# A change to a kernel

A Trainium2 kernel in Tile for eight cores. Each change is traced through the code before it is run; then its result is given, and at the end why.

## The inputs

From the reference program:

~~~python
D_MODEL = 4096
BATCH = 1
SEQ = 256
DEPTH = 1
CTX_LEN = 256
GRID_W = 64
MIX_WIDTH = D_MODEL
RET_WIDTH = MIX_WIDTH // 2
CONV_WIDTH = MIX_WIDTH - RET_WIDTH
RET_HEADS = 8
RET_HEAD_DIM = RET_WIDTH // RET_HEADS
RET_CHUNK = 128
CONV_KERNEL = 31
ROPE_BASE = 10000.0
NORM_EPS = 1e-6
IN_COLS = 4 * RET_WIDTH + 3 * CONV_WIDTH
kernel_name = "hymba_retention_conformer_dit_block"
_drawn_inputs = setup_float32
def setup_float32(seed: int = 0) -> dict:
    key = jax.random.key(0)
    ks = jax.random.split(key, 18)
    f32 = jnp.float32
    nrm = lambda k, s: jax.random.normal(k, s, f32)
    base_decay = jnp.log1p(-(2.0 ** (-5.0 - jnp.arange(RET_HEADS, dtype=f32))))
    return {
        "x": nrm(ks[0], (BATCH, SEQ, D_MODEL)),
        "c": nrm(ks[1], (BATCH, D_MODEL)),
        "ctx": nrm(ks[2], (BATCH, CTX_LEN, D_MODEL)),
        "c_ctx": nrm(ks[3], (D_MODEL,)),
        "ada_w": nrm(ks[4], (DEPTH, D_MODEL, 3 * D_MODEL)) * (0.5 * D_MODEL ** -0.5),
        "ada_b": 0.01 * nrm(ks[5], (DEPTH, 3 * D_MODEL)),
        "pre_norm_g": 1.0 + 0.05 * nrm(ks[6], (DEPTH, D_MODEL)),
        "post_norm_g": 1.0 + 0.05 * nrm(ks[7], (DEPTH, D_MODEL)),
        "w_in": nrm(ks[8], (DEPTH, D_MODEL, IN_COLS)) * (D_MODEL ** -0.5),
        "ret_log_decay_fwd": base_decay[None, :] * (1.0 + 0.1 * nrm(ks[9], (DEPTH, RET_HEADS))),
        "ret_log_decay_bwd": base_decay[None, :] * (1.0 + 0.1 * nrm(ks[10], (DEPTH, RET_HEADS))),
        "ret_gn_g": 1.0 + 0.05 * nrm(ks[11], (DEPTH, RET_WIDTH)),
        "conv_dw_w": nrm(ks[12], (DEPTH, CONV_KERNEL, CONV_WIDTH)) * (CONV_KERNEL ** -0.5),
        "conv_dw_b": 0.01 * nrm(ks[13], (DEPTH, CONV_WIDTH)),
        "conv_ln_g": 1.0 + 0.05 * nrm(ks[14], (DEPTH, CONV_WIDTH)),
        "conv_ln_b": 0.01 * nrm(ks[15], (DEPTH, CONV_WIDTH)),
        "w_out": nrm(ks[16], (DEPTH, MIX_WIDTH, D_MODEL)) * (MIX_WIDTH ** -0.5),
    }
def setup_float32(seed=0):
    import zlib
    import numpy as np
    out = dict(_drawn_inputs(seed))
    spreads = {}
    factors = {'ada_b': 4.012,
     'post_norm_g': 3.779,
     'ret_gn_g': 4.552,
     'conv_dw_b': 8.0,
     'conv_ln_g': 6.079,
     'conv_ln_b': 61.407}
    for name, (base, spread) in spreads.items():
        noise = np.random.default_rng([zlib.crc32(name.encode()), seed]).standard_normal(out[name].shape)
        drawn = base * np.exp(spread * noise) if base else spread * noise
        out[name] = __import__('jax').numpy.asarray(drawn.astype(out[name].dtype))
    for name, factor in factors.items():
        out[name] = (out[name] * factor).astype(out[name].dtype)
    return out
def setup_inputs():
    return {k: jnp.asarray(v).astype(jnp.bfloat16) for k, v in setup_float32(0).items()}
~~~

## The kernel

This version passes the check below.

~~~python
import math
import ml_dtypes
import numpy as np
from concourse import bass, mybir
F32 = mybir.dt.float32
BF16 = mybir.dt.bfloat16
Alu = mybir.AluOpType
Act = mybir.ActivationFunctionType
EPS = 1e-6
GROUPS = [list(range(8))]
S8 = ("core_a", "core_b", "hbm")
C_PERM, C_COS, C_SIN = 0, 128, 640
C_N = 1152
C0_ID, C0_SELV, C0_SEL4 = 0, 128, 130
C0_N = 134
def input_shard_spec():
    return {
        "ret_log_decay_fwd": (None, S8),
        "ret_log_decay_bwd": (None, S8),
        "ret_gn_g": (None, S8),
        "conv_dw_w": (None, None, S8),
        "conv_dw_b": (None, S8),
        "conv_ln_g": (None, S8),
        "conv_ln_b": (None, S8),
        "c": (None, S8),
        "c_ctx": (S8,),
        "ada_w": (None, S8, None),
        "w_out": (None, None, S8),
        "post_norm_g": (None, S8),
    }
def _const_tables():
    z = np.zeros((128, C0_N), np.float32)
    z[:, C0_ID:C0_ID + 128] = np.eye(128)
    z[0:32, C0_SELV] = 1.0
    z[32:64, C0_SELV + 1] = 1.0
    for R in range(8):
        for g in range(2):
            z[2 * R + g, C0_SEL4 + g] = 1.0
    t = np.zeros((128, C_N), np.float32)
    for c in range(128):
        t[(c + 64) % 128, C_PERM + c] = 1.0
    tok = np.arange(256, dtype=np.float32)
    pos = [np.floor(tok / 64), tok % 64]
    inv = (10000.0 ** (-np.arange(64, dtype=np.float32) / 64)).astype(np.float32)
    for h in range(2):
        ang = inv[:, None] * pos[h][None, :]
        cs, sn = np.cos(ang), np.sin(ang)
        t[:, C_COS + 256 * h:C_COS + 256 * (h + 1)] = np.concatenate([cs, cs], 0)
        t[:, C_SIN + 256 * h:C_SIN + 256 * (h + 1)] = np.concatenate([-sn, sn], 0)
    return z.astype(ml_dtypes.bfloat16), t.astype(ml_dtypes.bfloat16)
def kernel(tc, ins, outs):
    from contextlib import ExitStack
    with ExitStack() as es:
        _body(tc, ins, outs, es)
def _body(tc, ins, outs, es):
    nc = tc.nc
    ve, ac, pe, gp, sy = nc.vector, nc.scalar, nc.tensor, nc.gpsimd, nc.sync
    out = outs[0]
    x = ins["x"][0].rearrange("(t p) (c r n) -> t p c r n", p=128, c=4, r=8)
    ctx = ins["ctx"][0].rearrange("(t p) (c r n) -> t p c r n", p=128, c=4, r=8)
    ada_w = ins["ada_w"][0].rearrange("(kt p) n -> p kt n", p=128)
    ada_b = ins["ada_b"][0]
    w_in = ins["w_in"][0].rearrange("(kt p) n -> p kt n", p=128)
    w_out = ins["w_out"][0].rearrange("(kt p) n -> p kt n", p=128)
    crow = ins["c"][0].rearrange("(r f) -> r f", f=128)
    ccrow = ins["c_ctx"].rearrange("(r f) -> r f", f=128)
    c0t, c1t = _const_tables()
    c0_d = nc.inline_tensor(c0t, name="consts_a")
    c1_d = nc.inline_tensor(c1t, name="consts_b")
    P = lambda name, bufs=1: es.enter_context(tc.tile_pool(name=name, bufs=bufs))
    pp = P("persist")
    blkp = P("blkp", 19)
    hp = P("hp", 4)
    ep = P("ep", 2)
    tmp = P("tmp", 2)
    latep = P("latep", 4)
    psA = es.enter_context(tc.psum_pool(name="psA", bufs=5))
    psB = es.enter_context(tc.psum_pool(name="psB", bufs=3))
    def T(shape, dt, name):
        return pp.tile(shape, dt, name=name)
    def L(shape, dt, name):
        return latep.tile(shape, dt, name=name, tag="l2k")
    def psb(shape, dt, name):
        return psB.tile(shape, dt, name=name, tag="psB")
    cst0 = T([128, C0_N], BF16, "cst0")
    ac.dma_start(cst0[:], c0_d[:, :])
    v2 = T([8, 128], BF16, "v2")
    vb = T([12, 128], BF16, "vb")
    ac.dma_start(v2[0:4, :], crow)
    ac.dma_start(v2[4:8, :], ccrow)
    DEPTH = 4
    issued, gates = [], []
    def after(ld, ins):
        tc.add_manual_dep(ld.ins, ins.ins.name,
                          mybir.DependencyInfo(mybir.DependencyClass.Sync, mybir.DependencyReason.DATA))
    def bulk(ld):
        if len(issued) >= DEPTH:
            after(ld, issued[-DEPTH])
        for g in gates:
            after(ld, g)
        gates.clear()
        issued.append(ld)
    def blk(view, eng=sy):
        t = blkp.tile([128, 2048], BF16, name="blk", tag="blk")
        a = view.shape[1]
        v = t[:].rearrange("p (a b) -> p a b", a=a)
        for i in range(2):
            s = slice(i * a // 2, (i + 1) * a // 2)
            bulk(eng.dma_start(v[:, s], view[:, s]))
        return v
    def load_ada(c, t, h, eng=sy):
        base = 4096 * t + 1024 * c + 512 * h
        return blk(ada_w[:, :, base:base + 512], eng)
    def load_w(j, kb):
        W[j, kb] = blk(w_in[:, 8 * kb:8 * kb + 8, bass.ds(pid[0] * 256 + 2048 * j, 256)])
    W, ada, pid = {}, {}, []
    xs = T([128, 4, 512], BF16, "xs")
    def load_x(src, g0):
        for t in range(2):
            ld = sy.dma_start(xs[:, g0 + t, :].rearrange("p (c r n) -> p c r n", c=4, r=1), src[t][:, :, bass.ds(pid[0], 1), :])
            if g0 and gates:
                after(ld, gates[0])
    ada[0] = {}
    for h in range(2):
        ada[0][0, h] = load_ada(0, 0, h)
        if h == 0:
            pid.append(sy.partition_id())
            load_x(x, 0)
    brow = ada_b.rearrange("(t c r f) -> t c r f", t=3, c=4, r=8)
    for t in range(2):
        sy.dma_start(vb[4 * t:4 + 4 * t, :].rearrange("c (r f) -> c r f", r=1), brow[t][:, bass.ds(pid[0], 1), :])
    sy.dma_start(vb[8:12, :].rearrange("c (r f) -> c r f", r=1),
                 ins["pre_norm_g"][0].rearrange("(c r f) -> c r f", c=4, r=8)[:, bass.ds(pid[0], 1), :])
    for h in range(2):
        ada[0][1, h] = load_ada(0, 1, h)
    ORD0 = (4, 1, 2, 5, 6, 3, 0)
    ORD = (1, 2, 4, 5, 6, 3, 0)
    load_w(4, 0)
    cst = T([128, C_N], BF16, "cst")
    v3 = T([35, 256], BF16, "v3")
    lgr = T([1, 2], BF16, "lgr")
    gbp = T([1, 1024], BF16, "gbp")
    xo = T([128, 2, 512], BF16, "xo")
    ident = cst0[:, C0_ID:C0_ID + 128]
    selv = cst0[:, C0_SELV:C0_SELV + 2]
    perm = cst[:, C_PERM:C_PERM + 128]
    cosT = cst[:, C_COS:C_COS + 512]
    sinT = cst[:, C_SIN:C_SIN + 512]
    H = [hp.tile([128, 8, 512], BF16, name="H", tag="h") for _ in range(4)]
    G = [T([64, 256], BF16, f"G{c}") for c in range(4)]
    sG2 = [T([16, 128], F32, f"sG2{v}") for v in range(2)]
    cc_cm = tc.collective(replica_groups=GROUPS, sems=14,
                          shared_outs=[g[:] for g in sG2] + [g[:] for g in G] + [h[:] for h in H])
    cc = cc_cm.__enter__()
    s_h = [cc.sems[0:2], cc.sems[11:13], cc.sems[2:4], (cc.sems[4], cc.sems[13])]
    s_ss = cc.sems[5:7]
    s_a = cc.sems[7:11]
    pv = psb([128, 8], BF16, "pv")
    pe.transpose(pv[:], v2[:], ident[0:8, 0:8])
    csM = T([128, 4, 32], BF16, "csM")
    ve.memset(csM[:], 0.0)
    ac.activation(csM[:, :, 0:2], pv[:].rearrange("p (v k) -> p k v", v=2), Act.Silu)
    bT = T([128, 12], F32, "bT")
    def bias_t():
        pvb = psb([128, 12], BF16, "pvb")
        pe.transpose(pvb[:], vb[:], ident[0:12, 0:12])
        ve.tensor_copy(bT[:], pvb[:])
        ve.tensor_scalar_add(bT[:, 4:8], bT[:, 4:8], 1.0)
    cf = T([128, C0_N], F32, "cf")
    ve.tensor_copy(cf[:], cst0[:])
    identf = cf[:, C0_ID:C0_ID + 128]
    mhalf = T([128, 2], F32, "mhalf")
    ve.memset(mhalf[:], -0.5)
    epst = T([128, 1], F32, "epst")
    ve.memset(epst[:], EPS)
    ones = T([128, 128], BF16, "ones")
    ve.memset(ones[:], 1.0)
    onesf = T([128, 128], F32, "onesf")
    ve.memset(onesf[:], 1.0)
    def stats(v):
        ss = tmp.tile([128, 2], F32, name="ss", tag="ss")
        for g in range(2):
            junk = tmp.tile([128, 512], BF16, name="junk", tag="qb")
            ac.activation(junk[:], xs[:, 2 * v + g, :], Act.Square, accum_out=ss[:, g:g + 1])
        pst2 = psb([2, 128], F32, "pst2")
        pe.matmul(pst2[:], lhsT=ss[:], rhs=identf, start=True, stop=True)
        sr2 = tmp.tile([2, 128], F32, name="sr2", tag="sr2")
        ac.copy(sr2[:], pst2[:])
        inc = cc.remote_dma_broadcast_einops(sG2[v][:], sr2[:], remote_sem=s_ss[v], repeat="R p f -> S (R p) f")
        cc.wait_inc(s_ss[v], inc, acquire=[sG2[v][:]])
    stats(0)
    warm = T([128, 1], F32, "warm")
    ac.activation(warm[:], epst[:], Act.Sqrt)
    last_e = [None]
    def ada_mm(c):
        E = ep.tile([128, 8, 2, 128], BF16, name="E", tag="E")
        for t, h in ((0, 0), (0, 1), (1, 0), (1, 1)):
            ps = psb([128, 4, 128], F32, "psada")
            for k in range(4):
                pe.matmul(ps[32 * k:32 * k + 32, :, :], lhsT=csM[:, k, :], rhs=ada[c][t, h][:, k, :],
                          start=True, stop=True, tile_position=(0, 32 * k))
            ve.tensor_copy(E[:, 4 * h:4 * h + 2, t, :], ps[:, 0:2, :])
            last_e[0] = ac.copy(E[:, 4 * h + 2:4 * h + 4, t, :], ps[:, 2:4, :])
        inc = 0
        Ev = E[:].rearrange("p s t q -> p s (t q)")
        for v in range(2):
            inc += cc.remote_dma_broadcast_einops(G[c][32 * v:32 * v + 32, :], Ev[v::32], remote_sem=s_a[c],
                                                  rearrange="R j S f -> S (R j) f")
        cc.wait_inc(s_a[c], inc, acquire=[G[c][:]])
    xT = T([128, 4, 512], BF16, "xT")
    def x_norm(v):
        p4 = psb([128, 2], F32, "p4")
        pe.matmul(p4[:], lhsT=sG2[v][:], rhs=cf[0:16, C0_SEL4:C0_SEL4 + 2], start=True, stop=True)
        rs4 = tmp.tile([128, 2], F32, name="rs4", tag="rs4")
        ac.activation(rs4[:], p4[:], Act.Sqrt, bias=epst[:], scale=1.0 / 4096)
        ve.reciprocal(rs4[:], rs4[:])
        for g in range(2):
            ve.tensor_scalar_mul(xs[:, 2 * v + g, :], xs[:, 2 * v + g, :], rs4[:, g:g + 1])
        ps = psb([128, 4, 256], BF16, "pstr")
        for c in range(4):
            for g in range(2):
                pe.transpose(ps[:, c, 128 * g:128 * g + 128], xs[:, 2 * v + g, 128 * c:128 * c + 128], ident)
        ve.tensor_copy(xT[:, 0, 256 * v:256 * v + 256], ps[:, 0, :])
        ac.copy(xT[:, 1:4, 256 * v:256 * v + 256], ps[:, 1:4, :])
    def fold(c):
        ps = psb([128, 2, 2], F32, "psfold")
        for t in range(2):
            pe.matmul(ps[:, t, :], lhsT=G[c][:, 128 * t:128 * t + 128], rhs=selv[0:64, :], start=True, stop=True)
        AS = T([128, 2, 2], F32, f"AS{c}")
        ve.tensor_scalar(AS[:, 1, :], ps[:, 1, :], bT[:, 4 + c:5 + c], bT[:, 8 + c:9 + c], Alu.add, Alu.mult)
        ve.tensor_scalar_add(AS[:, 0, :], ps[:, 0, :], bT[:, c:c + 1])
        hl = T([128, 512], BF16, f"hl{c}")
        def mod(v):
            s = slice(256 * v, 256 * v + 256)
            return ve.tensor_scalar(hl[:, s], xT[:, c, s], AS[:, 1, v:v + 1], AS[:, 0, v:v + 1], Alu.mult, Alu.add)
        def send(v):
            sm = s_h[c][v]
            s = slice(256 * v, 256 * v + 256)
            inc = cc.remote_dma_broadcast_einops(H[c][:, :, s], hl[:, s], remote_sem=sm, repeat="R p f -> S p R f")
            cc.wait_inc(sm, inc, acquire=[H[c][:, :, s]])
        if c:
            mod(0)
            send(0)
            mod(1)
            send(1)
        return mod, send
    acc = {g: T([128, 512], F32, f"acc{g}") for g in (0, 1, 2, 3, 4, 5, 6, "kc", "vc")}
    def proj(g, kb):
        j = {"kc": 1, "vc": 2}.get(g, g)
        c0 = 256 if g in ("kc", "vc") else 0
        ps = psA.tile([128, 512], F32, name="psp", tag="psA")
        wt, ht = W[j, kb], H[kb]
        for h in range(2):
            o = ps[:, 256 * h:256 * h + 256]
            for k in range(8):
                if j == 2:
                    pe.matmul(o, lhsT=ht[:, k, c0 + 128 * h:c0 + 128 * h + 128], rhs=wt[:, k, :], start=k == 0, stop=k == 7)
                else:
                    pe.matmul(o, lhsT=wt[:, k, 128 * h:128 * h + 128], rhs=ht[:, k, c0:c0 + 256], start=k == 0, stop=k == 7)
        return ps
    GORD0 = (4, 1, 2, "kc", "vc", 5, 6, 3, 0)
    GORD = (1, 2, "kc", "vc", 4, 5, 6, 3, 0)
    ada_mm(0)
    bias_t()
    gates.append(last_e[0])
    load_x(ctx, 2)
    x_norm(0)
    mod, send = fold(0)
    gates.append(mod(0))
    for j in ORD0[1:3]:
        load_w(j, 0)
    send(0)
    stats(1)
    x_norm(1)
    mod(1)
    send(1)
    def tables_a():
        pv3 = psb([128, 2, 36], BF16, "pv3")
        for b in range(2):
            pe.transpose(pv3[:, b, 0:35], v3[:, 128 * b:128 * (b + 1)], ident[0:35, 0:35])
        ve.tensor_copy(v3T[:], pv3[:, :, 0:35])
        ve.tensor_scalar_mul(wch[:], v3T[:, :, 0:31], 0.5)
        plg = psb([128, 2], F32, "plg")
        pe.matmul(plg[:], lhsT=ones[0:1, :], rhs=lgr[:], start=True, stop=True)
        ve.tensor_copy(lgf[:], plg[:])
    v3T = T([128, 2, 35], F32, "v3T")
    wch = T([128, 2, 31], BF16, "wch")
    lgf = T([128, 2], F32, "lgf")
    mask = T([128, 4, 256], F32, "mask")
    def tables_mask():
        ln16 = T([128, 1], F32, "ln16")
        ve.memset(ln16[:], -math.log(16.0))
        bfb = T([128, 2], F32, "bfb")
        ve.tensor_scalar(bfb[:], lgf[:], 256.0, -math.log(16.0), Alu.mult, Alu.add)
        nlgb = T([128, 1], F32, "nlgb")
        ve.tensor_scalar_mul(nlgb[:], lgf[:, 1:2], -1.0)
        D = T([128, 256], F32, "D")
        gp.iota(D[:], [[1, 256]], base=0, channel_multiplier=-1, allow_small_or_imprecise_dtypes=True)
        for jt in range(2):
            tt_ = lambda n: tmp.tile([128, 256], F32, name=n, tag="t1k")
            d, p1 = tt_("d"), tt_("p1")
            ve.tensor_scalar_add(d[:], D[:], -128.0 * jt)
            ve.tensor_scalar_max(p1[:], d[:], 0.0)
            ac.activation(mask[:, jt], p1[:], Act.Exp, bias=ln16[:], scale=lgf[:, 0:1])
            p2, e2 = tt_("p2"), tt_("e2")
            ve.tensor_scalar(p2[:], d[:], -1.0, 0.0, Alu.mult, Alu.max)
            ac.activation(e2[:], p2[:], Act.Exp, bias=ln16[:], scale=lgf[:, 1:2])
            ve.tensor_tensor(mask[:, jt], mask[:, jt], e2[:], Alu.add)
            ne, dd = tt_("ne"), tt_("dd")
            ve.tensor_scalar(ne[:], D[:], 128.0 * jt, 1.0 / 16.0, Alu.not_equal, Alu.mult)
            ve.tensor_tensor(mask[:, jt], mask[:, jt], ne[:], Alu.subtract)
            ve.tensor_scalar_add(dd[:], D[:], -128.0 * jt)
            ac.activation(mask[:, 2 + jt], dd[:], Act.Exp, bias=bfb[:, 0:1], scale=lgf[:, 0:1])
            e3 = tt_("e3")
            ac.activation(e3[:], dd[:], Act.Exp, bias=bfb[:, 1:2], scale=nlgb[:])
            ve.tensor_tensor(mask[:, 2 + jt], mask[:, 2 + jt], e3[:], Alu.add)
    dg = T([128, 2, 31, 128], BF16, "dg")
    def build_dg(b, i):
        s = slice(8 * i, min(31, 8 * i + 8))
        n = s.stop - s.start
        ve.tensor_tensor(dg[:, b, s], wch[:, b, s].unsqueeze(2).to_broadcast([128, n, 128]),
                         ident.unsqueeze(1).to_broadcast([128, n, 128]), Alu.mult)
    def store(g, kb, ps):
        if kb == 0:
            ac.copy(acc[g][:], ps[:])
        else:
            ve.tensor_tensor(acc[g][:], ps[:], acc[g][:], Alu.add)
    for kb in range(3):
        for i, g in enumerate(GORD if kb else GORD0):
            if i == 0:
                ada[kb + 1] = {}
                for t, h in ((0, 0), (0, 1), (1, 0), (1, 1)):
                    ada[kb + 1][t, h] = load_ada(kb + 1, t, h)
                for j in (ORD[2:] if kb else ORD0[3:]):
                    load_w(j, kb)
                if kb == 1:
                    after(sy.dma_start(cst[:], c1_d[:, :]), issued[-1])
                    sy.dma_start(v3[0:31, :], ins["conv_dw_w"][0])
                    sy.dma_start(v3[31:32, :], ins["conv_dw_b"][:, :])
                    sy.dma_start(v3[32:33, :], ins["conv_ln_g"][:, :])
                    sy.dma_start(v3[33:34, :], ins["conv_ln_b"][:, :])
                    sy.dma_start(v3[34:35, :], ins["ret_gn_g"][:, :])
                    sy.dma_start(lgr[:, 0:1], ins["ret_log_decay_fwd"][:, :])
                    sy.dma_start(lgr[:, 1:2], ins["ret_log_decay_bwd"][:, :])
                    sy.dma_start(gbp[:, 512:1024], ins["post_norm_g"][:, :])
                for j in (ORD[:2] if kb < 2 else (4, 5)):
                    load_w(j, kb + 1)
            store(g, kb, proj(g, kb))
            if i == (3 if kb else 4):
                ada_mm(kb + 1)
            if i == 5:
                fold(kb + 1)
            if kb == 1 and i == 6:
                tables_a()
            if kb == 2 and i == 4:
                tables_mask()
            if kb == 2 and i < 8:
                build_dg(i // 4, i % 4)
    for j in (6, 3, 0, 1, 2):
        load_w(j, 3)
    wo = {}
    def load_wo(b):
        wo[b] = blk(w_out[:, 4 * b:4 * b + 4, :])
    cc_cm.__exit__(None, None, None)
    sy.dma_start(gbp[:, 0:512], ada_b[bass.ds(pid[0] * 512 + 8192, 512)].unsqueeze(0))
    ld = sy.dma_start(xo[:], ins["x"][0].rearrange("(t p) n -> p t n", p=128)[:, :, bass.ds(pid[0] * 512, 512)])
    after(ld, issued[-1])
    stG = L([8, 512], F32, "stG")
    Gg = T([32, 512], BF16, "Gg")
    Mc = hp.tile([128, 8, 512], BF16, name="Mc", tag="h")
    Mr = hp.tile([128, 8, 2, 256], BF16, name="Mr", tag="h")
    cc_cm = tc.collective(replica_groups=GROUPS, sems=5, shared_outs=[stG[:], Gg[:], Mc[:], Mr[:]])
    cc = cc_cm.__enter__()
    def fin(g):
        return proj(g, 3)
    psa = fin(4)
    ve.tensor_tensor(acc[4][:], psa[:], acc[4][:], Alu.add)
    psb_ = fin(5)
    ve.tensor_tensor(acc[5][:], psb_[:], acc[5][:], Alu.add)
    ac.activation(acc[5][:], acc[5][:], Act.Tanh, scale=0.5)
    up = T([128, 2, 288], BF16, "up")
    ve.memset(up[:, :, 0:16], 0.0)
    ve.memset(up[:, :, 270:288], 0.0)
    for b in range(2):
        s = slice(256 * b, 256 * b + 256)
        ve.scalar_tensor_tensor(up[:, b, 15:271], acc[5][:, s], 1.0, acc[4][:, s], Alu.add, Alu.mult)
    for b in range(4, 6):
        load_wo(b)
    gblk = {}
    def load_gate(b):
        gblk[b] = blk(ada_w[:, :, 8192 + 512 * b:8192 + 512 * b + 512])
    ps6 = fin(6)
    ve.tensor_tensor(acc[6][:], ps6[:], acc[6][:], Alu.add)
    sgc = acc[6]
    ac.activation(sgc[:], acc[6][:], Act.Silu)
    pc = psA.tile([128, 512], F32, name="pc", tag="psA")
    for b in range(2):
        for t in range(31):
            pe.matmul(pc[:, 256 * b:256 * b + 256], lhsT=dg[:, b, t, :], rhs=up[:, b, t:t + 256], start=t == 0, stop=t == 30)
    yc = L([128, 2, 512], BF16, "yc")
    for b in range(2):
        s = slice(256 * b, 256 * b + 256)
        ac.activation(yc[:, 0, s], pc[:, s], Act.Identity, bias=v3T[:, b, 31:32])
        ac.activation(yc[:, 1, s], pc[:, s], Act.Square, bias=v3T[:, b, 31:32])
    ps3 = fin(3)
    ve.tensor_tensor(acc[3][:], ps3[:], acc[3][:], Alu.add)
    sgr = acc[3]
    ac.activation(sgr[:], acc[3][:], Act.Silu)
    pst = psb([1, 512], F32, "pst")
    for w in range(2):
        for b in range(2):
            pe.matmul(pst[:, 256 * w:256 * w + 256], lhsT=ones[:, 0:1], rhs=yc[:, w, 256 * b:256 * b + 256], start=b == 0, stop=b == 1)
    st1 = L([1, 512], F32, "st1")
    ac.copy(st1[:], pst[:])
    inc = cc.remote_dma_broadcast_einops(stG[:], st1[:], remote_sem=cc.sems[0], repeat="R p f -> S (R p) f")
    cc.wait_inc(cc.sems[0], inc, acquire=[stG[:]])
    for b in range(6, 8):
        load_wo(b)
    for b in range(8):
        load_gate(b)
    kT = T([128, 2, 512], BF16, "kT")
    vv = T([128, 2, 512], BF16, "vv")
    qT = T([128, 2, 256], BF16, "qT")
    def rope(ps, a, dst):
        qb = tmp.tile([128, 512], BF16, name="qb", tag="qb")
        ve.tensor_tensor(qb[:], ps[:], a[:], Alu.add)
        pr = psA.tile([128, 512], F32, name="pr", tag="psA")
        for h in range(2):
            pe.matmul(pr[:, 256 * h:256 * h + 256], lhsT=perm, rhs=qb[:, 256 * h:256 * h + 256], start=True, stop=True)
        t1 = tmp.tile([128, 512], BF16, name="t1", tag="qb")
        ve.tensor_tensor(t1[:], qb[:], cosT, Alu.mult)
        t2 = tmp.tile([128, 512], BF16, name="t2", tag="qb")
        ve.tensor_tensor(t2[:], pr[:], sinT, Alu.mult)
        ve.tensor_tensor(dst, t1[:].rearrange("p (h t) -> p h t", h=2), t2[:].rearrange("p (h t) -> p h t", h=2), Alu.add)
    Eg = [ep.tile([128, 8, 256], BF16, name="Eg", tag="E") for _ in range(2)]
    def gate_mm(b):
        psg = psb([128, 512], F32, "psg")
        for k in range(4):
            pe.matmul(psg[32 * k:32 * k + 32, :], lhsT=csM[:, k, :], rhs=gblk[b][:, k, :],
                      start=True, stop=True, tile_position=(0, 32 * k))
        for i in range(2):
            ac.copy(Eg[i][:, b, :], psg[:, 256 * i:256 * i + 256])
    rope(fin(0), acc[0], qT[:])
    gate_mm(0)
    gate_mm(1)
    rope(fin(1), acc[1], kT[:, :, 0:256])
    gate_mm(2)
    gate_mm(3)
    def meanvar(p, n, name):
        mv = T([128, 2, 2], F32, name + "mv")
        ve.tensor_scalar_mul(mv[:], p[:], 1.0 / n)
        var = T([128, 2], F32, name + "var")
        ve.tensor_tensor(var[:], mv[:, 0, :], mv[:, 0, :], Alu.mult)
        ve.tensor_tensor(var[:], mv[:, 1, :], var[:], Alu.subtract)
        ve.tensor_scalar(var[:], var[:], 0.0, EPS, Alu.max, Alu.add)
        gp.tensor_tensor(mv[:, 1, :], var[:], mhalf[:], Alu.pow)
        ve.tensor_tensor(mv[:, 0, :], mv[:, 0, :], mv[:, 1, :], Alu.mult)
        dia = L([128, 2, 2, 128], F32, name + "dia")
        rep = psb([128, 2, 256], F32, name + "rep")
        mv_gn[0] = mv
        return dia, rep
    mv_gn = [None]
    def replicate(dia, rep, mv, tt):
        for w in range(2):
            ve.tensor_scalar_mul(dia[:, tt, w, :], identf, mv[:, 1 - w, tt:tt + 1])
        pe.matmul(rep[:, :, 128 * tt:128 * tt + 128], lhsT=onesf[:], rhs=dia[:, tt], start=True, stop=True)
    bc2 = lambda t, w: t[:, w, :].unsqueeze(1).to_broadcast([128, 2, 256])
    h2 = lambda t: t[:].rearrange("p (h t) -> p h t", h=2)
    pstc = psb([128, 2, 2], F32, "pstc")
    for w in range(2):
        for tt in range(2):
            pe.matmul(pstc[:, w, tt:tt + 1], lhsT=stG[:, 256 * w + 128 * tt:256 * w + 128 * tt + 128], rhs=onesf[0:8, 0:1], start=True, stop=True)
    dia, rep = meanvar(pstc, 2048.0, "ln")
    for tt in range(2):
        replicate(dia, rep, mv_gn[0], tt)
    z = acc[4][:].rearrange("p (h t) -> p h t", h=2)
    ve.tensor_tensor(z, h2(yc[:, 0]), bc2(rep, 0), Alu.mult)
    ve.tensor_tensor(z, z, bc2(rep, 1), Alu.subtract)
    for b in range(2):
        ac.activation(z[:, b], z[:, b], Act.Silu, bias=v3T[:, b, 33:34], scale=v3T[:, b, 32:33])
    mixc = T([128, 512], BF16, "mixc")
    ve.tensor_tensor(h2(mixc), z, h2(sgc), Alu.mult)
    def gather_mix(M, m, sm):
        inc = cc.remote_dma_broadcast_einops(M[:], m[:], remote_sem=sm, repeat="R p f -> S p R f")
        cc.wait_inc(sm, inc, acquire=[M[:]])
    gather_mix(Mc, mixc, cc.sems[1])
    ps = fin("kc")
    ve.tensor_tensor(kT[:, :, 256:512], ps[:].rearrange("p (h t) -> p h t", h=2),
                     acc["kc"][:].rearrange("p (h t) -> p h t", h=2), Alu.add)
    gate_mm(4)
    gate_mm(5)
    ps = fin(2)
    ve.tensor_tensor(vv[:, 0], ps[:], acc[2][:], Alu.add)
    gate_mm(6)
    gate_mm(7)
    PT = L([128, 4, 256], BF16, "PT")
    for jh in range(2):
        ps = psA.tile([128, 512], F32, name="pss", tag="psA")
        for j2 in range(2):
            jt = 2 * jh + j2
            for h in range(2):
                pe.matmul(ps[:, 256 * j2:256 * j2 + 256], lhsT=kT[:, h, 128 * jt:128 * jt + 128], rhs=qT[:, h, :],
                          start=h == 0, stop=h == 1)
        ve.tensor_tensor(PT[:, 2 * jh:2 * jh + 2, :], ps[:].rearrange("p (j t) -> p j t", j=2), mask[:, 2 * jh:2 * jh + 2, :], Alu.mult)
    inc = 0
    for i in range(2):
        inc += cc.remote_dma_broadcast_einops(Gg[:, 256 * i:256 * i + 256], Eg[i][0::32], remote_sem=cc.sems[3],
                                              rearrange="R j S f -> S (R j) f")
    cc.wait_inc(cc.sems[3], inc, acquire=[Gg[:]])
    ps = fin("vc")
    ve.tensor_tensor(vv[:, 1], ps[:], acc["vc"][:], Alu.add)
    pr = psA.tile([128, 512], F32, name="pret", tag="psA")
    for e in range(2):
        for jt in range(4):
            src = vv[:, jt // 2, 256 * (jt % 2) + 128 * e:256 * (jt % 2) + 128 * e + 128]
            pe.matmul(pr[:, 256 * e:256 * e + 256], lhsT=src, rhs=PT[:, jt, :], start=jt == 0, stop=jt == 3)
    rt = L([128, 2, 512], BF16, "rt")
    ve.tensor_copy(rt[:, 0], pr[:])
    ac.activation(rt[:, 1], pr[:], Act.Square)
    pstg = psb([128, 2, 2], F32, "pstg")
    for w in range(2):
        for tt in range(2):
            for e in range(2):
                pe.matmul(pstg[:, w, tt:tt + 1], lhsT=rt[:, w, 256 * e + 128 * tt:256 * e + 128 * tt + 128], rhs=ones[:, 0:1],
                          start=e == 0, stop=e == 1)
    dia, rep2 = meanvar(pstg, 256.0, "gn")
    z2 = acc[5][:].rearrange("p (h t) -> p h t", h=2)
    mixr = T([128, 2, 2, 128], BF16, "mixr")
    for tt in range(2):
        ts = slice(128 * tt, 128 * tt + 128)
        replicate(dia, rep2, mv_gn[0], tt)
        bct = lambda w: rep2[:, w, ts].unsqueeze(1).to_broadcast([128, 2, 128])
        ve.tensor_tensor(z2[:, :, ts], h2(rt[:, 0])[:, :, ts], bct(0), Alu.mult)
        ve.tensor_tensor(z2[:, :, ts], z2[:, :, ts], bct(1), Alu.subtract)
        for b in range(2):
            ve.scalar_tensor_tensor(mixr[:, tt, b, :], z2[:, b, ts], v3T[:, b, 34:35], sgr[:, 256 * b + 128 * tt:256 * b + 128 * tt + 128],
                                    Alu.mult, Alu.mult)
        sm = cc.sems[2 if tt == 0 else 4]
        inc = cc.remote_dma_broadcast_einops(Mr[:, :, tt, :], mixr[:, tt].rearrange("p b t -> p (b t)"), remote_sem=sm, repeat="R p f -> S p R f")
        cc.wait_inc(sm, inc, acquire=[Mr[:, :, tt, :]])
    for b in range(0, 4):
        load_wo(b)
    cc_cm.__exit__(None, None, None)
    F = [hp.tile([128, 8, 512], BF16, name="F", tag="h") for _ in range(2)]
    sG = [T([8, 128], F32, f"sG{tt}") for tt in range(2)]
    cc_cm = tc.collective(replica_groups=GROUPS, sems=4, shared_outs=[f[:] for f in F] + [s[:] for s in sG])
    cc = cc_cm.__enter__()
    py = [psA.tile([128, 512], F32, name="py", tag="psA") for _ in range(2)]
    def oproj(half, tt):
        for R in range(8):
            for b in range(2):
                i = 2 * R + b
                w = wo[(4 if half == 0 else 0) + i // 4]
                pe.matmul(py[tt][:], lhsT=Mc[:, R, 256 * b + 128 * tt:256 * b + 128 * tt + 128] if half == 0 else Mr[:, R, tt, 128 * b:128 * b + 128], rhs=w[:, i % 4, :],
                          start=half == 0 and i == 0, stop=half == 1 and i == 15)
    oproj(0, 0)
    oproj(0, 1)
    psg2 = psb([128, 512], F32, "psg2")
    pe.matmul(psg2[:], lhsT=ones[0:32, :], rhs=Gg[:], start=True, stop=False)
    pe.matmul(psg2[:], lhsT=ones[0:1, :], rhs=gbp[:, 0:512], start=False, stop=True)
    pgp = psb([128, 512], F32, "pgp")
    pe.matmul(pgp[:], lhsT=ones[0:1, :], rhs=gbp[:, 512:1024], start=True, stop=True)
    pgs = acc[2]
    ac.copy(pgs[:], pgp[:])
    gpr = acc["kc"]
    ve.tensor_tensor(gpr[:], psg2[:], pgs[:], Alu.mult)
    on8c = T([8, 1], F32, "on8c")
    ve.memset(on8c[:], 1.0)
    for tt in range(2):
        oproj(1, tt)
        sq = tmp.tile([128, 512], BF16, name="sq", tag="qb")
        ssy = T([128, 1], F32, f"ssy{tt}")
        ac.activation(sq[:], py[tt][:], Act.Square, accum_out=ssy[:])
        yg = acc[tt]
        ve.tensor_tensor(yg[:], py[tt][:], gpr[:], Alu.mult)
        pt = psb([1, 128], F32, "pt")
        pe.matmul(pt[:], lhsT=ssy[:], rhs=identf, start=True, stop=True)
        sr = T([1, 128], F32, f"sr{tt}")
        ac.copy(sr[:], pt[:])
        inc = cc.remote_dma_broadcast_einops(sG[tt][:], sr[:], remote_sem=cc.sems[2 * tt], repeat="R p f -> S (R p) f")
        cc.wait_inc(cc.sems[2 * tt], inc, acquire=[sG[tt][:]])
        pt2 = psb([128, 1], F32, "pt2")
        pe.matmul(pt2[:], lhsT=sG[tt][:], rhs=on8c[:], start=True, stop=True)
        rr = T([128, 1], F32, f"rr{tt}")
        ac.activation(rr[:], pt2[:], Act.Sqrt, bias=epst[:], scale=1.0 / 4096)
        ve.reciprocal(rr[:], rr[:])
        fo = T([128, 512], BF16, f"fo{tt}")
        ve.scalar_tensor_tensor(fo[:], yg[:], rr[:], xo[:, tt], Alu.mult, Alu.add)
        inc = cc.remote_dma_broadcast_einops(F[tt][:], fo[:], remote_sem=cc.sems[2 * tt + 1], repeat="R p f -> S p R f")
        cc.wait_inc(cc.sems[2 * tt + 1], inc, acquire=[F[tt][:]])
        sy.dma_start(out[0, 128 * tt:128 * tt + 128, :], F[tt][:].rearrange("p r f -> p (r f)"))
    cc_cm.__exit__(None, None, None)
~~~

## The check

Each version is built for the chip and then run in the instruction-level simulator with its race detector on. The run must end, and the outputs must be finite and agree with the reference within bounds. A version can fail by a data race, a semaphore race, a deadlock, NaN or inf, wrong values, a read of memory that it has not written, or a refusal by the build. The simulator fills memory that was never written with NaN and refuses most reads of bytes that still belong to an earlier tile. Tile gives a tile its slot at its first write; tiles of one tag take their slots in the order in which the code first writes them, while other ready work may be reordered; a deadlock over slots is found when the kernel is built.

## Change 1, to the kernel above

~~~diff
--- before.py
+++ after.py
@@ -136,6 +136,7 @@
     ORD0 = (4, 1, 2, 5, 6, 3, 0)
     ORD = (1, 2, 4, 5, 6, 3, 0)
     load_w(4, 0)
+    load_w(1, 0)
     cst = T([128, C_N], BF16, "cst")
     v3 = T([35, 256], BF16, "v3")
     lgr = T([1, 2], BF16, "lgr")
@@ -267,7 +268,7 @@
     x_norm(0)
     mod, send = fold(0)
     gates.append(mod(0))
-    for j in ORD0[1:3]:
+    for j in ORD0[2:3]:
         load_w(j, 0)
     send(0)
     stats(1)
@@ -280,11 +281,13 @@
             pe.transpose(pv3[:, b, 0:35], v3[:, 128 * b:128 * (b + 1)], ident[0:35, 0:35])
         ve.tensor_copy(v3T[:], pv3[:, :, 0:35])
         ve.tensor_scalar_mul(wch[:], v3T[:, :, 0:31], 0.5)
+        ve.tensor_scalar_mul(wchf[:], v3T[:, 1, 0:31], 0.5)
         plg = psb([128, 2], F32, "plg")
         pe.matmul(plg[:], lhsT=ones[0:1, :], rhs=lgr[:], start=True, stop=True)
         ve.tensor_copy(lgf[:], plg[:])
     v3T = T([128, 2, 35], F32, "v3T")
     wch = T([128, 2, 31], BF16, "wch")
+    wchf = T([128, 31], F32, "wchf")
     lgf = T([128, 2], F32, "lgf")
     mask = T([128, 4, 256], F32, "mask")
     def tables_mask():
@@ -314,11 +317,11 @@
             e3 = tt_("e3")
             ac.activation(e3[:], dd[:], Act.Exp, bias=bfb[:, 1:2], scale=nlgb[:])
             ve.tensor_tensor(mask[:, 2 + jt], mask[:, 2 + jt], e3[:], Alu.add)
-    dg = T([128, 2, 31, 128], BF16, "dg")
-    def build_dg(b, i):
+    dg = T([128, 31, 128], BF16, "dg")
+    def build_dg(i):
         s = slice(8 * i, min(31, 8 * i + 8))
         n = s.stop - s.start
-        ve.tensor_tensor(dg[:, b, s], wch[:, b, s].unsqueeze(2).to_broadcast([128, n, 128]),
+        ve.tensor_tensor(dg[:, s], wch[:, 0, s].unsqueeze(2).to_broadcast([128, n, 128]),
                          ident.unsqueeze(1).to_broadcast([128, n, 128]), Alu.mult)
     def store(g, kb, ps):
         if kb == 0:
@@ -334,7 +337,6 @@
                 for j in (ORD[2:] if kb else ORD0[3:]):
                     load_w(j, kb)
                 if kb == 1:
-                    after(sy.dma_start(cst[:], c1_d[:, :]), issued[-1])
                     sy.dma_start(v3[0:31, :], ins["conv_dw_w"][0])
                     sy.dma_start(v3[31:32, :], ins["conv_dw_b"][:, :])
                     sy.dma_start(v3[32:33, :], ins["conv_ln_g"][:, :])
@@ -352,19 +354,16 @@
                 fold(kb + 1)
             if kb == 1 and i == 6:
                 tables_a()
-            if kb == 2 and i == 4:
+            if kb == 2 and i == 6:
                 tables_mask()
-            if kb == 2 and i < 8:
-                build_dg(i // 4, i % 4)
+            if kb == 2 and i < 4:
+                build_dg(i)
     for j in (6, 3, 0, 1, 2):
         load_w(j, 3)
     wo = {}
     def load_wo(b):
         wo[b] = blk(w_out[:, 4 * b:4 * b + 4, :])
     cc_cm.__exit__(None, None, None)
-    sy.dma_start(gbp[:, 0:512], ada_b[bass.ds(pid[0] * 512 + 8192, 512)].unsqueeze(0))
-    ld = sy.dma_start(xo[:], ins["x"][0].rearrange("(t p) n -> p t n", p=128)[:, :, bass.ds(pid[0] * 512, 512)])
-    after(ld, issued[-1])
     stG = L([8, 512], F32, "stG")
     Gg = T([32, 512], BF16, "Gg")
     Mc = hp.tile([128, 8, 512], BF16, name="Mc", tag="h")
@@ -381,9 +380,17 @@
     up = T([128, 2, 288], BF16, "up")
     ve.memset(up[:, :, 0:16], 0.0)
     ve.memset(up[:, :, 270:288], 0.0)
-    for b in range(2):
+    for b in (1, 0):
         s = slice(256 * b, 256 * b + 256)
         ve.scalar_tensor_tensor(up[:, b, 15:271], acc[5][:, s], 1.0, acc[4][:, s], Alu.add, Alu.mult)
+    cva = acc[5][:, 256:512]
+    def conv_dve(lo, hi):
+        for t in range(lo, hi):
+            if t == 0:
+                ve.tensor_scalar(cva, up[:, 1, 0:256], wchf[:, 0:1], v3T[:, 1, 31:32], Alu.mult, Alu.add)
+            else:
+                ve.scalar_tensor_tensor(cva, up[:, 1, t:t + 256], wchf[:, t:t + 1], cva, Alu.mult, Alu.add)
+    conv_dve(0, 10)
     for b in range(4, 6):
         load_wo(b)
     gblk = {}
@@ -393,31 +400,18 @@
     ve.tensor_tensor(acc[6][:], ps6[:], acc[6][:], Alu.add)
     sgc = acc[6]
     ac.activation(sgc[:], acc[6][:], Act.Silu)
-    pc = psA.tile([128, 512], F32, name="pc", tag="psA")
-    for b in range(2):
-        for t in range(31):
-            pe.matmul(pc[:, 256 * b:256 * b + 256], lhsT=dg[:, b, t, :], rhs=up[:, b, t:t + 256], start=t == 0, stop=t == 30)
+    pc = psA.tile([128, 256], F32, name="pc", tag="psA")
+    for t in range(31):
+        pe.matmul(pc[:], lhsT=dg[:, t, :], rhs=up[:, 0, t:t + 256], start=t == 0, stop=t == 30)
     yc = L([128, 2, 512], BF16, "yc")
-    for b in range(2):
-        s = slice(256 * b, 256 * b + 256)
-        ac.activation(yc[:, 0, s], pc[:, s], Act.Identity, bias=v3T[:, b, 31:32])
-        ac.activation(yc[:, 1, s], pc[:, s], Act.Square, bias=v3T[:, b, 31:32])
+    bias0 = v3T[:, 0, 31:32]
+    ac.activation(yc[:, 0, 0:256], pc[:], Act.Identity, bias=bias0)
+    ac.activation(yc[:, 1, 0:256], pc[:], Act.Square, bias=bias0)
+    conv_dve(10, 20)
     ps3 = fin(3)
     ve.tensor_tensor(acc[3][:], ps3[:], acc[3][:], Alu.add)
     sgr = acc[3]
     ac.activation(sgr[:], acc[3][:], Act.Silu)
-    pst = psb([1, 512], F32, "pst")
-    for w in range(2):
-        for b in range(2):
-            pe.matmul(pst[:, 256 * w:256 * w + 256], lhsT=ones[:, 0:1], rhs=yc[:, w, 256 * b:256 * b + 256], start=b == 0, stop=b == 1)
-    st1 = L([1, 512], F32, "st1")
-    ac.copy(st1[:], pst[:])
-    inc = cc.remote_dma_broadcast_einops(stG[:], st1[:], remote_sem=cc.sems[0], repeat="R p f -> S (R p) f")
-    cc.wait_inc(cc.sems[0], inc, acquire=[stG[:]])
-    for b in range(6, 8):
-        load_wo(b)
-    for b in range(8):
-        load_gate(b)
     kT = T([128, 2, 512], BF16, "kT")
     vv = T([128, 2, 512], BF16, "vv")
     qT = T([128, 2, 256], BF16, "qT")
@@ -440,7 +434,26 @@
                       start=True, stop=True, tile_position=(0, 32 * k))
         for i in range(2):
             ac.copy(Eg[i][:, b, :], psg[:, 256 * i:256 * i + 256])
+    conv_dve(20, 31)
     rope(fin(0), acc[0], qT[:])
+    ac.copy(yc[:, 0, 256:512], cva)
+    ac.activation(yc[:, 1, 256:512], cva, Act.Square)
+    pst = psb([1, 512], F32, "pst")
+    for w in range(2):
+        for b in range(2):
+            pe.matmul(pst[:, 256 * w:256 * w + 256], lhsT=ones[:, 0:1], rhs=yc[:, w, 256 * b:256 * b + 256], start=b == 0, stop=b == 1)
+    st1 = L([1, 512], F32, "st1")
+    ac.copy(st1[:], pst[:])
+    inc = cc.remote_dma_broadcast_einops(stG[:], st1[:], remote_sem=cc.sems[0], repeat="R p f -> S (R p) f")
+    cc.wait_inc(cc.sems[0], inc, acquire=[stG[:]])
+    for b in range(6, 8):
+        load_wo(b)
+    for b in range(8):
+        load_gate(b)
+        if b == 0:
+            after(sy.dma_start(cst[:], c1_d[:, :]), issued[-1])
+    after(sy.dma_start(gbp[:, 0:512], ada_b[bass.ds(pid[0] * 512 + 8192, 512)].unsqueeze(0)), issued[-1])
+    after(sy.dma_start(xo[:], ins["x"][0].rearrange("(t p) n -> p t n", p=128)[:, :, bass.ds(pid[0] * 512, 512)]), issued[-1])
     gate_mm(0)
     gate_mm(1)
     rope(fin(1), acc[1], kT[:, :, 0:256])
@@ -523,10 +536,12 @@
             for e in range(2):
                 pe.matmul(pstg[:, w, tt:tt + 1], lhsT=rt[:, w, 256 * e + 128 * tt:256 * e + 128 * tt + 128], rhs=ones[:, 0:1],
                           start=e == 0, stop=e == 1)
+    for b in range(0, 4):
+        load_wo(b)
     dia, rep2 = meanvar(pstg, 256.0, "gn")
     z2 = acc[5][:].rearrange("p (h t) -> p h t", h=2)
     mixr = T([128, 2, 2, 128], BF16, "mixr")
-    for tt in range(2):
+    def ret_out(tt):
         ts = slice(128 * tt, 128 * tt + 128)
         replicate(dia, rep2, mv_gn[0], tt)
         bct = lambda w: rep2[:, w, ts].unsqueeze(1).to_broadcast([128, 2, 128])
@@ -538,23 +553,24 @@
         sm = cc.sems[2 if tt == 0 else 4]
         inc = cc.remote_dma_broadcast_einops(Mr[:, :, tt, :], mixr[:, tt].rearrange("p b t -> p (b t)"), remote_sem=sm, repeat="R p f -> S p R f")
         cc.wait_inc(sm, inc, acquire=[Mr[:, :, tt, :]])
-    for b in range(0, 4):
-        load_wo(b)
-    cc_cm.__exit__(None, None, None)
-    F = [hp.tile([128, 8, 512], BF16, name="F", tag="h") for _ in range(2)]
-    sG = [T([8, 128], F32, f"sG{tt}") for tt in range(2)]
-    cc_cm = tc.collective(replica_groups=GROUPS, sems=4, shared_outs=[f[:] for f in F] + [s[:] for s in sG])
-    cc = cc_cm.__enter__()
     py = [psA.tile([128, 512], F32, name="py", tag="psA") for _ in range(2)]
-    def oproj(half, tt):
-        for R in range(8):
+    def oproj(half, tt, rs=range(8)):
+        for R in rs:
             for b in range(2):
                 i = 2 * R + b
                 w = wo[(4 if half == 0 else 0) + i // 4]
                 pe.matmul(py[tt][:], lhsT=Mc[:, R, 256 * b + 128 * tt:256 * b + 128 * tt + 128] if half == 0 else Mr[:, R, tt, 128 * b:128 * b + 128], rhs=w[:, i % 4, :],
                           start=half == 0 and i == 0, stop=half == 1 and i == 15)
     oproj(0, 0)
-    oproj(0, 1)
+    ret_out(0)
+    oproj(0, 1, range(4))
+    ret_out(1)
+    oproj(0, 1, range(4, 8))
+    cc_cm.__exit__(None, None, None)
+    F = [hp.tile([128, 8, 512], BF16, name="F", tag="h") for _ in range(2)]
+    sG = [T([8, 128], F32, f"sG{tt}") for tt in range(2)]
+    cc_cm = tc.collective(replica_groups=GROUPS, sems=4, shared_outs=[f[:] for f in F] + [s[:] for s in sG])
+    cc = cc_cm.__enter__()
     psg2 = psb([128, 512], F32, "psg2")
     pe.matmul(psg2[:], lhsT=ones[0:32, :], rhs=Gg[:], start=True, stop=False)
     pe.matmul(psg2[:], lhsT=ones[0:1, :], rhs=gbp[:, 0:512], start=False, stop=True)
~~~

### Trace

1. Hunks in order.
 - `load_w(1, 0)` moves ahead of the gates, and `ORD0[1:3]` becomes `ORD0[2:3]`. This touches tag `blk`, 19 slots.
 - `wchf`, F32 [128, 31], is added and written in `tables_a`.
 - `dg` shrinks to [128, 31, 128], and `build_dg` takes one index.
 - The kb == 1 DMA into `cst` is removed.
 - `tables_mask` moves to i == 6, and `build_dg` runs for i < 4.
 - The loads of `gbp[:, 0:512]` and `xo` leave their place after the first collective.
 - `up` is built for b = 1 and then 0; `conv_dve` is added, working in `acc[5][:, 256:512]`.
 - `pc` becomes [128, 256], and `yc` is filled by halves.
 - The block with `pst`, `st1`, the `stG` broadcast, `load_wo(6..7)` and the `load_gate` calls moves below `rope(fin(0), ...)`. The `cst`, `gbp` and `xo` DMAs now follow inside or after it.
 - `load_wo(0..3)` moves before `meanvar(pstg, ...)`; `ret_out` becomes a function; `py` and the first half of `oproj` move into the second collective.

2. Early weight load. Is `W[1, 0]` still written once and before `proj(1, 0)`? The early load takes `ORD0[1]` = 1, and `ORD0[2:3]` = (2,) gives W[2, 0]. `ORD0[3:]` gives 5, 6, 3, 0. Together with W[4, 0], all seven j are loaded once. Slots before kb = 0 are four `ada`, W4, W1 and W2, which is 7 of 19. The issue order of those blocks is the same; only the gate position differs. Nothing here can starve.

3. `wchf`. `ve.tensor_scalar_mul(wchf[:], v3T[:, 1, 0:31], 0.5)` follows `ve.tensor_copy(v3T[:], ...)` in the same function, and `tables_a` is called at kb = 1, i = 6. The readers are in `conv_dve`, after all of kb = 2. The scalar columns are fp32 [128, 1], which the Trainium skill allows as per-partition scalars. The DVE read after write is ordered by Tile's semaphores. Closed.

4. `dg`. For i = 0..3, `s` is 0:8, 8:16, 16:24 and 24:31, so all 31 taps of block 0 are written. The matmul reads `dg[:, t, :]` for t = 0..30. `wch[:, 0, s]` was written in kb = 1. Shapes are [128, n, 128] on both sides.

5. DVE convolution. Does `cva` overwrite data still needed? `up[:, 1, ...]` and then `up[:, 0, ...]` are made from `acc[5]` before `conv_dve(0, 10)`, so both halves of tanh have been consumed.
 - First trip, t = 0: `up[:, 1, 0:256] * wchf[:, 0:1] + v3T[:, 1, 31:32]`.
 - Middle trip, t = 15: it reads `up[:, 1, 15:271]` and adds to `cva` in place over identical elements.
 - Last trip, t = 30: it reads columns 30:286 of 288, and `ve.memset(up[:, :, 270:288], 0.0)` with the data through 270 covers them.
 
 The ranges 0..9, 10..19 and 20..30 make 31 taps, with the bias added once. `ac.copy(yc[:, 0, 256:512], cva)` and the Square follow the last tap in the code, so Tile orders them. The later `z2 = acc[5]` writes follow those reads.

6. `cst` moved. Which lines read it? `perm = cst[:, C_PERM:C_PERM + 128]`, `cosT` and `sinT` are views of `cst`. `rope` reads them: `lhsT=perm`, `qb[:], cosT` and `pr[:], sinT`. The first call in the new code stands right after `conv_dve(20, 31)`:
 `rope(fin(0), acc[0], qT[:])`.
 After that come `ac.copy(yc[:, 0, 256:512], cva)`, `pst`, `st1`, the `stG` broadcast, `load_wo(6)`, `load_wo(7)` and the loop `for b in range(8): load_gate(b)`. In its trip b = 0 stands
 `after(sy.dma_start(cst[:], c1_d[:, :]), issued[-1])`.
 Is there any other writer of `cst`? `cst0` is a separate tile with its own DMA, and `cf` copies `cst0`. The old kb == 1 write is deleted by the diff. So the only write of `cst` is traced after the first `rope`.

7. Can scheduling rescue it? Tile derives dependencies from the order in which accesses are traced. For `cst` the rope reads come first, so the later DMA is a write after a read: it is held until the perm matmul and both multiplies of the first `rope` have finished. The `after` calls add only the wait on `issued[-1]`, which delays the DMA further. No edge makes `rope(fin(0))` wait for the DMA. The tile also has no slot before its first write, so at trace time the read is of a tile with no contents. Only the second rope, `rope(fin(1), acc[1], kT[:, :, 0:256])`, follows the write and reads good data. The first rope reads 128 columns of `perm` and 512 each of `cosT` and `sinT`, never written on any schedule.

8. Remaining moves.
 - `gbp[:, 0:512]` is read by the `psg2` matmul and `xo` by `fo`, both well after their new DMAs.
 - `blk`: seven W[j, 3], `wo` 4..7 and eight gates make 19. `wo` 0..3 need four more slots, and W[4, 3], W[5, 3], W[6, 3] and W[3, 3] are released by their `fin` calls, all earlier in the code. No wait on a later reader arises.
 - `latep`, four slots: the code's first writes run `stG` (in `shared_outs`, at the collective's opening), `yc`, `st1`, the `ln` dia, then `PT`, `rt`, the `gn` dia. These fit as readers finish.
 - `psA`: `pret` is consumed by `rt`, and `py` takes two of five banks.
 - `oproj(0, 1, range(4))` starts at i = 0, and `range(4, 8)` continues at i = 8 with no new start. The two `py` tiles hold separate banks, so an interleaved `start` clears nothing of the other.
 - `Mc` is acquired by its `wait_inc`, and `F` waits for H slots as before. No fault appears here.

9. Weighing. The read of `cst` before its only write is certain on every schedule and precedes everything that depends on q. If unwritten bytes were let through, NaN would run through `qT` into the scores, but the unwritten read itself comes first. A build that stops on the tile having no slot would be reporting the same fault. The forecast is a failure by a read of memory that was never written.

Verdict before the run: it reads memory that it has not written, or goes out of bounds (chance of passing: 3 in 100).

### Result

The version read memory that it had not written, or went out of bounds.

~~~text
concourse.bass_interp.WorkerFailure: Worker process crashed during simulation: 1 (exit code 1), 2 (exit code 1), 3 (exit code 1), 4 (exit code 1), 5 (exit code 1), 6 (exit code 1), 8 (exit code 1)
Worker 1 raised RuntimeError: Attempt to read data for sbuf tensor cst_150 (id: 16) accessed memory that's uninitialized
(The other workers' errors are in this exception's `raised`, and on stderr.)
~~~

## Trying a fix

Steps 6 and 7 found it: Worker 1's `cst_150` (id: 16) is the tile `cst`, read uninitialized by `rope(fin(0), acc[0], qT[:])`. The repair must trace its only DMA before that call; directly after `load_wo(4)` and `load_wo(5)` keeps it out of kb == 1.

~~~diff
--- before.py
+++ after.py
@@ -394,4 +394,5 @@
     for b in range(4, 6):
         load_wo(b)
+    after(sy.dma_start(cst[:], c1_d[:, :]), issued[-1])
     gblk = {}
     def load_gate(b):
@@ -451,6 +452,4 @@
     for b in range(8):
         load_gate(b)
-        if b == 0:
-            after(sy.dma_start(cst[:], c1_d[:, :]), issued[-1])
     after(sy.dma_start(gbp[:, 0:512], ada_b[bass.ds(pid[0] * 512 + 8192, 512)].unsqueeze(0)), issued[-1])
     after(sy.dma_start(xo[:], ins["x"][0].rearrange("(t p) n -> p t n", p=128)[:, :, bass.ds(pid[0] * 512, 512)]), issued[-1])
~~~

The DMA now writes all of `cst` before `perm`, `cosT` and `sinT` are read, so both ropes wait for it. It waits only for the second half of the `wo[5]` load, whose slot needs no reader behind the rope, so no cycle arises. `cst` already has its own space. The remaining risk is a fault hidden behind the crash, in the moved `oproj` and `ret_out` or in the DVE taps; their slots, banks and ranges count out correctly. Chance of passing: 88 in 100.

The patched version passed the check.

The run confirms that the whole patched version passes; it was not run on a chip. The patch cures the fault, since all readers of `cst` now follow its DMA in the trace. It gives up the place behind `load_gate(0)`: the load is now traced ahead of `wo` 6 and 7 and all gate blocks. Restoring the DMA at kb == 1 would also order the reads, but would undo that move. No run tested the other hunks one by one.

## Why change 1 failed

The rule, from the code order and Tile's tracking, is that a read traced before the only write gets no dependency on it. The write is ordered after the read instead, and a manual dependency on the write only delays it more. Before the change, the DMA at kb == 1 protected both `rope` calls.

A chip would meet the fault too: no instruction of this kernel puts the tables there before that read, so `qT` would be built from leftover bytes (not run).

The trace in hindsight. The forecast before change 1 was right. Step 6 decided it by listing the readers of `cst` and finding its sole write traced below `rope(fin(0), ...)`; step 7 holds too, since no edge runs from the DMA to that first read. The doubt in step 9, a build that stops because the tile has no slot, is settled: the program was built, and the read stopped the simulator. The patched version keeps the other moves of step 8, so none of those fails the check.

To carry over. When a change moves or removes a write of a tile, or moves one of its readers, confirm that every part read has a write traced before that read, looking through views such as `perm` and `cosT`; a manual dependency on the load does not make earlier readers wait for it.
